# A change to a kernel

A Trainium2 kernel in raw Bass. Each change is traced through the code before it is run; then its result is given, and at the end why.

## The inputs

From the reference program:

~~~python
D_MODEL = 1024
BATCH = 1
SEQ = 256
DEPTH = 2
CHUNK = 64
Q_BLOCK = 128
CONV_WIDTH = 1024
CONV_GROUPS = 16
CONV_K = 3
MLA_HEADS = 16
QK_NOPE = 64
QK_ROPE = 32
V_DIM = 64
Q_LORA = 256
KV_LORA = 128
ROPE_THETA = 10000.0
N_BRANCH = 2
D_FF_DENSE = 2816
N_EXPERTS = 8
TOP_K = 2
D_FF_EXPERT = 1792
N_DENSE = (DEPTH + 1) // 2
N_MOE = DEPTH // 2
EPS = 1e-6
IN_SIZES = (CONV_WIDTH, CONV_WIDTH, CONV_WIDTH, Q_LORA, KV_LORA + QK_ROPE, N_BRANCH * D_MODEL)
IN_COLS = sum(IN_SIZES)
kernel_name = "hybrid_shortconv_mla_moe_trunk"
_drawn_inputs = setup_inputs
def setup_inputs(seed: int = 0) -> dict:
    key = jax.random.key(seed)
    ks = jax.random.split(key, 32)
    def nrm(k, shape, fan_in):
        return jax.random.normal(k, shape, jnp.float32) * (fan_in ** -0.5)
    def gain(k, shape):
        return 1.0 + 0.05 * jax.random.normal(k, shape, jnp.float32)
    x = jax.random.normal(ks[0], (BATCH, SEQ, D_MODEL), jnp.float32)
    offset = jax.random.randint(ks[1], (BATCH,), 0, 64, dtype=jnp.int32) * CHUNK
    positions = offset[:, None] + jnp.arange(SEQ, dtype=jnp.int32)[None, :]
    H = MLA_HEADS
    return {
        "x": x,
        "positions": positions,
        "norm_mix": gain(ks[2], (DEPTH, D_MODEL)),
        "w_in": nrm(ks[3], (DEPTH, D_MODEL, IN_COLS), D_MODEL),
        "b_gate": 0.02 * jax.random.normal(ks[4], (DEPTH, N_BRANCH * D_MODEL), jnp.float32),
        "conv_w": nrm(ks[5], (DEPTH, CONV_K, 1, CONV_WIDTH), CONV_K),
        "w_conv_out": nrm(ks[6], (DEPTH, CONV_WIDTH, D_MODEL), CONV_WIDTH),
        "norm_q": gain(ks[7], (DEPTH, Q_LORA)),
        "norm_kv": gain(ks[8], (DEPTH, KV_LORA)),
        "w_uq": nrm(ks[9], (DEPTH, Q_LORA, H * (QK_NOPE + QK_ROPE)), Q_LORA),
        "w_ukv": nrm(ks[10], (DEPTH, KV_LORA, H * (QK_NOPE + V_DIM)), KV_LORA),
        "w_attn_out": nrm(ks[11], (DEPTH, H * V_DIM, D_MODEL), H * V_DIM),
        "w_mix_out": nrm(ks[12], (DEPTH, D_MODEL, D_MODEL), D_MODEL),
        "norm_ffn": gain(ks[13], (DEPTH, D_MODEL)),
        "dense_w_gate": nrm(ks[14], (N_DENSE, D_MODEL, D_FF_DENSE), D_MODEL),
        "dense_w_up": nrm(ks[15], (N_DENSE, D_MODEL, D_FF_DENSE), D_MODEL),
        "dense_w_down": nrm(ks[16], (N_DENSE, D_FF_DENSE, D_MODEL), D_FF_DENSE),
        "router_w": nrm(ks[17], (N_MOE, D_MODEL, N_EXPERTS), D_MODEL),
        "moe_w_gate": nrm(ks[18], (N_MOE, N_EXPERTS, D_MODEL, D_FF_EXPERT), D_MODEL),
        "moe_w_up": nrm(ks[19], (N_MOE, N_EXPERTS, D_MODEL, D_FF_EXPERT), D_MODEL),
        "moe_w_down": nrm(ks[20], (N_MOE, N_EXPERTS, D_FF_EXPERT, D_MODEL), D_FF_EXPERT),
        "norm_final": gain(ks[21], (D_MODEL,)),
    }
def setup_inputs(seed=0):
    import zlib
    import numpy as np
    out = dict(_drawn_inputs(seed))
    spreads = {}
    factors = {'norm_q': 2.828, 'norm_kv': 3.466}
    for name, (base, spread) in spreads.items():
        noise = np.random.default_rng([zlib.crc32(name.encode()), seed]).standard_normal(out[name].shape)
        drawn = base * np.exp(spread * noise) if base else spread * noise
        out[name] = __import__('jax').numpy.asarray(drawn.astype(out[name].dtype))
    for name, factor in factors.items():
        out[name] = (out[name] * factor).astype(out[name].dtype)
    return out
~~~

## The kernel

This version passes the check below. Parts that the changes do not touch are left out, as marked.

~~~python
from contextlib import ExitStack
import concourse.bass as bass
import numpy as np
from concourse import mybir
F32 = mybir.dt.float32
F32R = mybir.dt.float32r
I32 = mybir.dt.int32
U32 = mybir.dt.uint32
ACT = mybir.ActivationFunctionType
ALU = mybir.AluOpType
AX = mybir.AxisListType.X
ds = bass.ds
P = 128
D = 1024
KC = D // P
S = 256
NT = S // P
DEPTH = 2
CHUNK = 64
CONV_K = 3
HEADS, NOPE, ROPE, VD = 16, 64, 32, 64
QK = NOPE + ROPE
RH = ROPE // 2
Q_LORA, KV_LORA = 256, 128
LAT = Q_LORA + KV_LORA + ROPE
LC = (Q_LORA + KV_LORA) // P
# ... lines 27 to 31 left out
NB = 512
HB = 256
HC = HB // P
SLOT = 2048
ROW = 2048
G_CHUNKS = ((0, 3), (3, 3), (6, 2))
COL_B, COL_C, COL_U, COL_LAT, COL_G = 0, D, 2 * D, 3 * D, 3 * D + LAT
BLK_LAT, BLK_CU, BLK_B, BLK_GATE0, BLK_UQ, BLK_UKV, BLK_CONV, BLK_GATE, BLK_CONV1, BLK_ATT, BLK_MIX, MIXER = (
    0, 1, 5, 7, 8, 9, 10, 11, 14, 15, 17, 19)
DENSE = F_DENSE // HB
MIX = (0, MIXER + DENSE)
FFN = (MIXER, 2 * MIXER + DENSE)
SLAB_SIZES = tuple(n * NB for _, n in G_CHUNKS)
LAT_SIZES = tuple(n * LAT for _, n in G_CHUNKS)
UQ_SIZES = (2 * NB,) * 3
UKV_SIZES = (2 * NB, NB, NB)
# ... lines 48 to 50 left out
def weight_slot(block, j):
    if isinstance(block, int) and (block >= MIX[1] or (block, j) == (MIX[1] - 1, 2)):
        return (j + 1) % 3
    return j
# ... lines 55 to 71 stand in the diff
GATE_CHUNKS = [0, 2, 3, 4, 6, 7, 8]
GATE_CHUNKS_LAST = [0, 2, 3, 4, 5, 6, 8]
HALF = F_EXPERT // 2
# ... lines 75 to 80 left out
GRANULES = [(r, k, n) for r in range(ROUNDS) for k in range(STEPS + 1) for n in range(GU_N + HK)
# ... lines 82 to 128 left out
def build_trunk(nc, x, positions, norm_mix, w_in, b_gate, conv_w, w_conv_out, norm_q, norm_kv, w_uq, w_ukv,
# ... lines 130 to 132 left out
    with ctx:
        sizeof = 4
        at = [(nc.sbuf_base + 31) // 32 * 32]
        def place(name, shape, dt=F32):
            t = nc.alloc_sbuf_tensor_at(name, shape, dt, offset=at[0])
            at[0] += (int(np.prod(shape[1:])) * sizeof + 31) // 32 * 32
            return t
        def regions(*groups):
            start, end, got = at[0], at[0], []
            for group in groups:
                at[0] = start
                got += [place(*t) for t in group]
                end = max(end, at[0])
            at[0] = end
            return got
        def sem(name):
            return ctx.enter_context(nc.semaphore(name))
        ident = place("ident", [P, P])
        cos = place("cos", [P, NT, RH])
        sin = place("sin", [P, NT, RH])
        COL_LAT_GAIN, COL_NORM = DEPTH * CONV_K * KC, DEPTH * (CONV_K * KC + LC)
# ... lines 154 to 169 left out
        raw, _, h_hi, h_lo = regions(
            [("raw", [P, 2, 3, SLOT])],
            [("raw_pad", [P, H_SLOTS[0], SLOT_W]), ("h_hi", [P, NT, D], F32R), ("h_lo", [P, NT, D], F32R)])
        w_hi = place("w_hi", [P, 3, SLOT], F32R)
        w_lo = place("w_lo", [P, 3, SLOT], F32R)
# ... lines 175 to 178 left out
        mixed, y_hi, y_lo = regions(
            [("mixed", [P, NT, D])],
            [("y_hi", [P, D], F32R), ("y_lo", [P, D], F32R)])
        gates, xn_hi, xn_lo, weighted_sum, hg = regions(
# ... lines 183 to 198 stand in the diff
             ("fold", [P, HALF], F32R),
             ("sel", [P, NT, 2 * P], F32R),
             ("selT", [P, 2, 2, S], F32R),
# ... lines 202 to 205 left out
             ("gate_sorted", [P, NT, EXPERTS]), ("slot_gate", [P, 2, 2])],
            [("early_pad", [P, 3, NT, D]), ("ang", [P, 4, NT, RH]), ("turns", [P, 4, NT, RH]), ("rowc", [NCOL, P]), ("row0", [KC, P]),
             ("pos_i", [P, NT], I32), ("posf", [P, NT]), ("freq", [P, RH])])
# ... lines 209 to 217 stand in the diff
        raw_slot = raw[:, :, :, :].rearrange("p a j (u n) -> p (a j u) n", n=SLOT_W)
        acc = proj[:, 1, :, :].rearrange("p t (c s) -> p (t c) s", s=S)
        hT = mixed[:, :, :].rearrange("p t (c s) -> p (t c) s", s=S)
        s_buf = mixed[:, 1, NB:NB + 3 * P]
# ... lines 222 to 228 stand in the diff
        y_of = ((y_hi, y_lo), (y1_hi, y1_lo))
        hT_small = [b[:, :].rearrange("p (c x s) -> p c x s", x=2, s=SMALL) for b in (hT_hi_buf, hT_lo_buf)]
# ... lines 231 to 237 stand in the diff
        raw_in = [sem(f"raw_in{j}") for j in range(3)]
        hi_made = [sem(f"hi_made{j}") for j in range(3)]
        lo_made = [sem(f"lo_made{j}") for j in range(3)]
        used = [sem(f"used{j}") for j in range(3)]
        h_in = [sem(f"h_in{u}") for u in range(2)]
        rows_in, gain_in, bias_in, router_in, pos_in = (sem(n) for n in (
            "rows_in", "gain_in", "bias_in", "router_in", "pos_in"))
        ident_made, consts_made, cols_tr, cols_made = (sem(n) for n in ("ident_made", "consts_made", "cols_tr", "cols_made"))
        row0_in, gain0_tr, gain0_made, first_hi, first_lo = (sem(n) for n in (
            "row0_in", "gain0_tr", "gain0_made", "first_hi", "first_lo"))
        first_in = [sem(f"first_in{c}") for c in range(KC)]
        first_tr, first_aT_hi, first_aT_lo = (sem(n) for n in ("first_tr", "first_aT_hi", "first_aT_lo"))
        sq_act, sq_dve, rstd_made = (sem(n) for n in ("sq_act", "sq_dve", "rstd_made"))
        tr_made, tr_hi, tr_lo = (sem(n) for n in ("tr_made", "tr_hi", "tr_lo"))
        out_made, act_out, dve_out = sem("out_made"), [sem("act_out0"), sem("act_out1")], [sem("dve_out0"), sem("dve_out1")]
        lat_squared, lat_rstd_made, lat_scaled, lat_tr, lat_hi, lat_lo = (sem(n) for n in (
            "lat_squared", "lat_rstd_made", "lat_scaled", "lat_tr", "lat_hi", "lat_lo"))
# ... lines 255 to 264 stand in the diff
        xn_hi_made, xn_lo_made, chosen_made, ranks_made, iota_made, flag_made, sel_made, x_hi_tr, x_lo_tr, x_hi_in, x_lo_in, selT_tr, selT_in, y_hi_made, y_lo_made, back_made = (
            sem(n) for n in ("xn_hi_made", "xn_lo_made", "chosen_made", "ranks_made", "iota_made", "flag_made", "sel_made", "x_hi_tr", "x_lo_tr",
                             "x_hi_in", "x_lo_in", "selT_tr", "selT_in", "y_hi_made", "y_lo_made", "back_made"))
        e_raw_in = [sem(f"e_raw_in{s}") for s in range(RAW_SLOTS)]
        e_hi_made, e_lo_made, e_used, e_silu_made, e_hid_made, e_hid_tr, e_hT_hi_made, e_hT_lo_made = (sem(n) for n in (
            "e_hi_made", "e_lo_made", "e_used", "e_silu_made", "e_hid_made", "e_hid_tr", "e_hT_hi_made", "e_hT_lo_made"))
        logits_made, lmax_made, lexp_made, rw_scaled, hT_act, hT_dve, ones_made, angle_made, sines_made = (sem(n) for n in (
            "logits_made", "lmax_made", "lexp_made", "rw_scaled", "hT_act", "hT_dve", "ones_made", "angle_made", "sines_made"))
        weighed, squared, var_made, weighted, scaled_act, scaled_dve, h_hi_made, h_lo_made, first_columns, order_made, gates_made, gate_tr, gate_in, e_fold_made, e_folded = (sem(n) for n in (
# ... lines 274 to 298 left out
        def tap_col(L, n, c):
            at_col = (L * CONV_K + n) * KC + c
            return cols[:, at_col:at_col + 1]
        def latent_gain_col(L, c):
            at_col = COL_LAT_GAIN + (2 * L + c if c < 2 else 2 * DEPTH + L)
# ... lines 304 to 306 left out
        def norm_gain_col(N, c):
            if N == 0:
                return gain0[:, c:c + 1]
            at_col = COL_NORM + (N % 2 * DEPTH + N // 2) * KC + c
            return cols[:, at_col:at_col + 1]
        def wait_out(eng, L, pair, t):
            if t == 0:
                eng.wait_ge(out_made, OUTS * L + 1 + pair + 1 - (2 if pair >= PAIR_CONV else 0))
            else:
                b, j = ((BLK_CU + pair, 2) if pair < PAIR_UQ else (BLK_UQ, pair - PAIR_UQ) if pair < PAIR_UKV else
                        (BLK_CONV + pair - PAIR_CONV, 2))
                eng.wait_ge(used[j], MIX[L] + b + 1)
        def kinds_apart(t):
            return t.rearrange("p (h x d) -> p x h d", x=2, d=VD)
        def kinds_first(t):
            return t.rearrange("p (x h d) -> p x h d", x=2, d=VD)
        def keys_bank(n):
# ... lines 324 to 329 stand in the diff
            if pair >= 2:
                wait_read(eng, L, pair - 2, t)
# ... lines 332 to 379 left out
        block = ctx.enter_context(nc.Block())
        @block.sync
        def _(sp):
            loaded_reg = sp.alloc_register("loaded")
            def load(b, j, first, parts, settled=False):
                at_span_start = isinstance(b, int) and b == first
                before = {FFN[0]: MIX[0], MIX[1]: FFN[0], FFN[1]: MIX[1]}.get(first) if at_span_start else first
                loaded = raw_value(b - 1, j, before) if settled or b >= 1 else None
                if not isinstance(b, int):
                    sp.reg_mov(loaded_reg, loaded)
                    loaded = sp.snap(loaded_reg)
                if settled or b >= 2:
                    sp.wait_ge(lo_made[j], b - 1)
                if settled or b >= 1:
                    sp.wait_ge(raw_in[j], loaded)
                for dst, src in parts:
                    sp.dma_start(dst, src).then_inc(raw_in[j], 16)
            def slot(b, j, n, width):
                return raw[:, b % 2, j, 0:n * width].rearrange("p (c n) -> p c n", n=width)
# ... lines 399 to 401 left out
            def chunks(w):
                return w.rearrange("(c p) n -> p c n", p=P)
# ... lines 404 to 420 left out
            for L in range(DEPTH):
                B = MIX[L]
                w_in_c = chunks(w_in[L])
                if L == 0:
                    for c, j, at_c in FIRST[2:]:
                        if c == 4:
                            input_half(1)
                        sp.dma_start(raw[:, 0, j, at_c * LAT:(at_c + 1) * LAT], w_in_c[:, c, COL_LAT:COL_LAT + LAT]).then_inc(
# ... lines 429 to 431 left out
                for s, col in enumerate((COL_C, COL_C + NB, COL_U, COL_U + NB, COL_B, COL_B + NB)):
                    slab(B + BLK_CU + s, B, w_in_c, col)
# ... lines 434 to 440 stand in the diff
                slab(B + BLK_CONV, B, chunks(w_conv_out[L]), 0)
                for g in range(1, 4):
# ... lines 443 to 450 left out
                else:
                    def expert_loads(r):
# ... lines 453 to 455 left out
                        for i in range(PER_ROUND * r, PER_ROUND * (r + 1)):
                            _, k, n = GRANULES[i]
# ... lines 458 to 486 left out
        def _(pool):
            links = [0]
            def link(ins):
                links[0] += 1
                ins.then_inc(pool_link, 1)
                pool.wait_ge(pool_link, links[0])
# ... lines 493 to 515 left out
            for L in range(DEPTH):
# ... lines 517 to 526 left out
                if L == 0:
                    pool.wait_ge(out_made, 3)
                    for t in range(NT):
# ... lines 530 to 538 stand in the diff
                    pool.iota(iota_i[:, :], pattern=[[1, ROUNDS * P]], base=1, channel_multiplier=0).then_inc(iota_made, 1)
                    link(pool.memset(ones[:, :], 1.0))
                    pool.affine_select(out=tri[:, :], in_=ones[:, :], compare_op=ALU.is_ge, fill=0.0, base=0,
# ... lines 542 to 554 left out
        def _(act):
            def hi(b, j, n, first, settled=False, by_kind=False):
                act.wait_ge(raw_in[j], raw_value(b, j, first))
                if settled or b >= 1:
                    reader, value = free_after(b, j) if isinstance(b, int) else (j, b)
                    act.wait_ge(used[reader], value)
                dst, src = w_hi[:, weight_slot(b, j), 0:n], raw[:, b % 2, j, 0:n]
                if by_kind:
                    dst, src = kinds_first(dst), kinds_apart(src)
                act.activation(dst, src, ACT.Copy).then_inc(hi_made[j], 1)
            def his(L, b):
                first = MIX[L] if b < MIXER else FFN[L]
# ... lines 567 to 583 left out
            def first_hi_of(b, first, part):
                cols_of = (slice(0, NB), slice(NB, SLAB_SIZES[0]))[part]
                act.wait_ge(raw_in[0], raw_value(b, 0, first))
                reader, value = free_after(b, 0)
                act.wait_ge(used[reader], value)
                act.activation(w_hi[:, weight_slot(b, 0), cols_of], raw[:, b % 2, 0, cols_of], ACT.Copy).then_inc((chunk_hi, hi_made[0])[part], 1)
            def values_in(L, c):
                act.wait_ge(used[2 * c], MIX[L] + BLK_UKV + 1)
# ... lines 592 to 600 stand in the diff
                    act.activation(dst(t), bank[2 * (pair % 2) + t][:, :], ACT.Copy,
                                   scale=rstd[2 * L][:, t:t + 1] if pair < PAIR_UQ else 1.0).then_inc(act_out[t], 1)
            def mixer(L):
# ... lines 604 to 649 left out
                for p in range(6):
# ... lines 651 to 664 left out
                    if p == 4:
                        for n in range(4):
                            act.wait_ge(z_tr, 4 * L + n + 1)
                            act.activation(zT[:, 2 * n:2 * n + 2, :], bank[B_T + n][:, :].rearrange("p (c s) -> p c s", s=S),
                                           ACT.Copy).then_inc(z_in, 1)
                hi(B + BLK_GATE0, 2, SLAB_SIZES[2], B)
                hi(B + BLK_UQ, 0, UQ_SIZES[0], B)
                for n in range(4):
                    act.wait_ge(prod_made, 4 * L + n + 1)
# ... lines 674 to 683 stand in the diff
                for j in (1, 2):
                    hi(B + BLK_CONV, j, SLAB_SIZES[j], B)
                values_in(L, 1)
# ... lines 687 to 693 stand in the diff
                    act.wait_ge(p_tr, HEADS * L + n - 1)
                    if n >= 4:
                        act.wait_ge(o_made, head_pairs(L, n // 2 - 1))
                    act.activation(pT[n % 2], bank[B_PT][:, 0:3 * P], ACT.Copy).then_inc(p_in, 1)
                def attended_hi(banks):
                    act.wait_ge(used[2], B + BLK_GATE + 3)
                    for n in banks:
# ... lines 701 to 711 stand in the diff
                        act.wait_ge(max_made, 2 * (HEADS * L + n))
                        if n >= 2:
                            act.wait_ge(p_tr, HEADS * L + n - 1)
                        act.activation(p_buf[:, 0:P], s_buf[:, 0:P], ACT.Exp, bias=neg_max[:, 0:1], scale=-1.0,
                                       accum_out=row_sum[:, 0:1]).then_inc(p_made, 1)
                        act.activation(p_buf[:, P:3 * P], s_buf[:, P:3 * P], ACT.Exp, bias=neg_max[:, 1:2], scale=-1.0,
                                       accum_out=row_sum[:, 1:2]).then_inc(p_made, 1)
# ... lines 719 to 877 left out
            def experts(r):
# ... lines 879 to 914 left out
                for i in range(PER_ROUND * r, PER_ROUND * (r + 1), 2):
                    for x in (i, i + 1):
# ... lines 917 to 922 left out
                        _, k, n = GRANULES[x]
# ... lines 924 to 942 left out
        def _(dve):
            links = [0]
            def link(*ins):
                for i in ins:
                    links[0] += 1
                    i.then_inc(dve_link, 1)
                dve.wait_ge(dve_link, links[0])
            def lo(b, j, n, by_kind=False):
                s = weight_slot(b, j)
                dve.wait_ge(hi_made[j], b + 1)
                dst, src, high = w_lo[:, s, 0:n], raw[:, b % 2, j, 0:n], w_hi[:, s, 0:n].bitcast(F32)
                if by_kind:
                    dst, src, high = kinds_first(dst), kinds_apart(src), kinds_first(high)
                dve.tensor_tensor(dst, src, high, ALU.subtract).then_inc(lo_made[j], 1)
            def first_lo_of(b, turn, part):
                cols_of = (slice(0, NB), slice(NB, SLAB_SIZES[0]))[part]
                dve.wait_ge((chunk_hi, hi_made[0])[part], (turn, b + 1)[part])
                s = weight_slot(b, 0)
# ... lines 961 to 969 stand in the diff
            def square_tile(N):
                wait_residual(dve, N)
# ... lines 972 to 1006 left out
            def heads_of(t, d):
                return t.rearrange("p (h d) -> p h d", d=d)
# ... lines 1009 to 1037 left out
            def mixer(L):
# ... lines 1039 to 1091 left out
                for p in range(6):
# ... lines 1093 to 1097 left out
                    if p == 1:
                        for c in range(LC):
                            dve.wait_ge(lat_hi, LC * L + (2 if c < 2 else 3))
                            dve.scalar_tensor_tensor(out=lT_lo[:, c, :], in0=bank[B_LT + c // 2][:, c % 2 * S:(c % 2 + 1) * S],
                                                     scalar=latent_gain_col(L, c),
# ... lines 1103 to 1109 stand in the diff
                            dve.tensor_tensor(proj[:, 0, t, :], proj[:, 0, t, :], proj[:, 1, t, :], ALU.mult).then_inc(z_made, 1)
                    if p == 4:
                        dve.wait_ge(z_in, 4 * L + 4)
# ... lines 1113 to 1122 left out
                for n in range(4):
                    part = acc[:, 2 * n:2 * n + 2, :]
                    dve.wait_ge(b_tr, 4 * L + n + 1)
                    dve.tensor_tensor(part, part, bank[B_T + n][:, :].rearrange("p (c s) -> p c s", s=S), ALU.mult).then_inc(prod_made, 1)
# ... lines 1127 to 1129 left out
                    dve.tensor_tensor(bT_lo[:, 2 * n:2 * n + 2, :], part, bT_hi[:, 2 * n:2 * n + 2, :].bitcast(F32),
                                      ALU.subtract).then_inc(prod_lo, 1)
                lo(B + BLK_UQ, 1, UQ_SIZES[1])
# ... lines 1133 to 1140 stand in the diff
                first_lo_of(B + BLK_CONV, L + 2, 1)
                move_keys(L, 2)
                move_keys(L, 3)
                for j in (1, 2):
# ... lines 1145 to 1151 stand in the diff
                        dve.wait_ge(heads_ready, 4 * L + 2)
                    link(dve.tensor_tensor(r[0], q1, c_b, ALU.mult), dve.tensor_tensor(r[1], q2, s_b, ALU.mult),
                         dve.tensor_tensor(r[2], q1, s_b, ALU.mult), dve.tensor_tensor(r[3], q2, c_b, ALU.mult))
# ... lines 1155 to 1160 stand in the diff
                        link(dve.reciprocal(row_inv, row_sum))
                        dve.tensor_scalar(p_buf[:, 0:P], p_buf[:, 0:P], row_inv[:, 0:1], None, ALU.mult).then_inc(p_scaled, 1)
# ... lines 1163 to 1168 left out
                    if 1 <= n <= HEADS:
                        dve.wait_ge(s_made, HEADS * L + n)
# ... lines 1171 to 1177 stand in the diff
                        dve.wait_ge(o_made, head_pairs(L, n // 2 - 1))
                        dve.tensor_copy(oT[:, n // 2 - 2, :], bank[B_O][:, 0:S]).then_inc(o_in, 1)
# ... lines 1180 to 1279 left out
            first = COL_NORM + (DEPTH + 1) * KC
# ... lines 1281 to 1392 left out
            def experts(r):
# ... lines 1394 to 1428 left out
                for i in range(PER_ROUND * r, PER_ROUND * (r + 1)):
                    _, k, n = GRANULES[i]
# ... lines 1431 to 1449 left out
        def _(pe):
            def product(dst, x_hi, x_lo, b_hi, b_lo, start, stop):
                pe.matmul(dst, x_hi, b_hi, start=start, stop=False)
                pe.matmul(dst, x_hi, b_lo, start=False, stop=False)
                return pe.matmul(dst, x_lo, b_hi, start=False, stop=stop)
            def tile(m, c, t):
                return m[:, c, t * P:(t + 1) * P]
            def w(L, j, c, n, width, m):
                return m[:, weight_slot(MIX[L], j), c * width:c * width + n]
            def slab(L, b, pair, x_hi, x_lo, use=None, after_granule_0=None, first_chunk=0):
                for j, (c0, nc_) in enumerate(G_CHUNKS):
# ... lines 1461 to 1466 left out
                    order = [(c, t) for c in range(nc_) for t in range(NT)] if by_chunk else [
# ... lines 1468 to 1505 left out
            def ukv(m, L, j, what):
                n = UKV_SIZES[j] // 2
                return m[:, weight_slot(MIX[L], j), what * n:(what + 1) * n]
            def values(L, t, c, j, cols_of):
# ... lines 1510 to 1520 stand in the diff
                    pe.wait_ge(row0_in, 16)
                    pe.transpose(bank[7][:, 0:KC], row0[:, :], ident[0:KC, 0:KC]).then_inc(gain0_tr, 1)
                    transpose_input(0)
                    keep_busy(B_LAT + 1, 8)
                for j, (c0, nc_) in enumerate(G_CHUNKS):
                    if L:
                        pe.wait_ge(lo_made[j], MIX[L] + BLK_LAT + 1)
# ... lines 1528 to 1573 left out
                def transpose_b():
                    for t in range(NT):
                        wait_read(pe, L, PAIR_B + 1, t)
# ... lines 1577 to 1603 stand in the diff
                        last = values(L, t, 1, j, slice((j - 1) * HB, j * HB))
# ... lines 1605 to 1610 stand in the diff
                        b, s = BLK_GATE + g, n % GATE_SLOTS
                        for c in range(*(GATE_CHUNKS_LAST if g == 2 else GATE_CHUNKS)[s:s + 2]):
                            j = c // 3
                            if c % 3 == 0:
                                pe.wait_ge(lo_made[j], MIX[L] + b + 1)
                            for t in range(NT):
                                if c == 0:
                                    wait_pair_free(pe, L, PAIR_GATE + g, t)
                                last = product(bank[2 * ((PAIR_GATE + g) % 2) + t][:, :], tile(aT_hi, c, t), tile(aT_lo, c, t),
                                               w(L, j, c % 3, NB, NB, w_hi), w(L, j, c % 3, NB, NB, w_lo), c == 0, c == KC - 1)
                                if c == KC - 1 and t == 0:
# ... lines 1622 to 1647 stand in the diff
                        if n >= 3:
                            pe.wait_ge(p_in, HEADS * L + n - 2)
                        for m in range(3):
                            last = pe.transpose(bank[B_PT][:, m * P:(m + 1) * P], p_buf[:, m * P:(m + 1) * P], ident[:, :])
                        last.then_inc(p_tr, 1)
                    if n >= 4 and n % 2 == 0:
                        j = n // 2 - 2
                        pe.wait_ge(p_in, HEADS * L + n - 2)
                        pe.wait_ge(o_in, head_pairs(L, j))
                        for kt, keys_part, cols_of in ((0, slice(0, S), slice(0, S)), (1, slice(S, 3 * P), slice(P, S))):
                            for x in range(2):
                                last = pe.matmul(bank[B_O][x * VD:(x + 1) * VD, cols_of], v[:, kt, (2 * j + x) * VD:(2 * j + x + 1) * VD],
                                                 pT[x][:, keys_part], start=kt == 0, stop=kt == 1, skip_group_check=True)
# ... lines 1661 to 1667 stand in the diff
                        transpose_tokens(src, tr_made, (u,))
                    return transposes
# ... lines 1670 to 1674 left out
            def gate_up(F, fb, j, between_tiles=None):
                pe.wait_ge(lo_made[j], F + 1)
# ... lines 1677 to 1947 left out
~~~

## The check

Each version is built for the chip and then run in the instruction-level simulator with its race detector on. The run must end, and the outputs must be finite and agree with the reference within bounds. A version can fail by a data race, a semaphore race, a deadlock, NaN or inf, wrong values, a read of memory that it has not written, or a refusal by the build. The simulator fills memory that was never written with NaN and refuses most reads of bytes that still belong to an earlier tile.

## Change 1, to the kernel above

~~~diff
--- before.py
+++ after.py
@@ -55,17 +55,18 @@
 def free_after(block, j):
     return {(MIX[1] - 1, 2): (0, MIX[1]), (MIX[1], 0): (1, MIX[1]), (MIX[1], 1): (2, MIX[1] - 1)}.get((block, j), (j, block))
 def raw_value(block, j, first):
+    paired = (0 if first == MIX[0] else 2 if first == FFN[1] else 1) + (first in MIX and block >= first + BLK_UQ)
     if j == 2:
-        return 16 * (block + 1)
+        return 16 * (block + 1) + 16 * paired
     doubled = {MIX[0]: 0, FFN[0]: 0, MIX[1]: DENSE, FFN[1]: DENSE}[first]
-    return 16 * (first + doubled) + (32 if first in FFN else 16) * (block - first + 1)
+    return 16 * (first + doubled + paired) + (32 if first in FFN else 16) * (block - first + 1)
 GRANULE_AHEAD = {6 * g + s: (BLK_GATE + g + 1, j) for g in range(2) for s, j in ((2, 0), (4, 1), (6, 2))}
 GRANULE_AHEAD.update({14: (BLK_CONV1, 0), HEADS + 2: (BLK_CONV1, 1)})
 LOW_PART_AT = {6 * g + s: (BLK_GATE + g + 1, j) for g in range(2) for s, j in ((3, 0), (6, 1), (7, 2))}
 LOW_PART_AT.update({HEADS + 1: (BLK_CONV1, 0), HEADS + 2: (BLK_CONV1, 1)})
 BIAS_AT = {8: 1, 14: 2}
 PAIR_CU, PAIR_B, PAIR_GATE0, PAIR_UQ, PAIR_UKV, PAIR_CONV, PAIR_GATE, PAIR_CONV1, PAIR_ATT, PAIR_MIX, PAIRS = (
-    0, 4, 6, 7, 10, 12, 13, 16, 17, 19, 21)
+    0, 4, 6, 7, 8, 10, 11, 14, 15, 17, 19)
 GATE_BLK = (BLK_GATE0, BLK_GATE, BLK_GATE + 1, BLK_GATE + 2)
 GATE_PAIR = (PAIR_GATE0, PAIR_GATE, PAIR_GATE + 1, PAIR_GATE + 2)
 GATE_SLOTS = 6
@@ -183,16 +184,16 @@
             [("gates", [P, NT, 2 * D])],
             [("xn_hi", [P, NT, D], F32R), ("xn_lo", [P, NT, D], F32R)],
             [("weighted_sum", [P, NT, D]), ("hg", [P, NT, D])])
-        xs, lT_hi, lT_lo, y1_hi, y1_lo = regions(
+        xs, lT_hi, lT_lo, rope_k2, y1_hi, y1_lo = regions(
             [("xs", [P, NT, D])],
-            [("lT_hi", [P, LC, S], F32R), ("lT_lo", [P, LC, S], F32R)],
+            [("lT_hi", [P, LC, S], F32R), ("lT_lo", [P, LC, S], F32R), ("rope_k2", [P, 2, S])],
             [("y1_hi", [P, D], F32R), ("y1_lo", [P, D], F32R)])
         bT_hi, bT_lo, w_hi_more, w_lo_more = regions(
             [("bT_hi", [P, KC, S], F32R), ("bT_lo", [P, KC, S], F32R)],
             [("w_hi_more", [P, 2, SLOT_W], F32R), ("w_lo_more", [P, 2, SLOT_W], F32R)])
-        (proj, zT, q, kT, v, sg_buf, hid_buf, hT_hi_buf, hT_lo_buf, rt, fold, sel, selT, slot_no, token_slot, chosen, tri, ones, tri_r, ones_r, counts, flag, iota_i, shift, ident_r, key, key_base, top, order, rank_of, moved, slot_sorted, gate_sorted, slot_gate, _, ang, turns, rowc, row0, pos_i, posf, freq) = regions(
+        (proj, zT, qT, kT, v, sg_buf, hid_buf, hT_hi_buf, hT_lo_buf, rt, fold, sel, selT, slot_no, token_slot, chosen, tri, ones, tri_r, ones_r, counts, flag, iota_i, shift, ident_r, key, key_base, top, order, rank_of, moved, slot_sorted, gate_sorted, slot_gate, _, ang, turns, rowc, row0, pos_i, posf, freq) = regions(
             [("proj", [P, 3, NT, D]), ("zT", [P, KC, S])],
-            [("q", [P, NT, HEADS * QK]), ("kT", [P, 3 * HEADS // 4, S]), ("v", [P, NT, HEADS * VD])],
+            [("qT", [P, 3 * HEADS // 4, S]), ("kT", [P, 3 * HEADS // 4, S]), ("v", [P, NT, HEADS * VD])],
             [("sg_buf", [P, HALF]), ("hid_buf", [P, HALF]),
              ("hT_hi_buf", [P, HALF], F32R), ("hT_lo_buf", [P, HALF], F32R),
              ("rt", [P, NT, 11, EXPERTS]),
@@ -209,9 +210,8 @@
         mask, p_buf, pT_even, gain = regions(
             [("mask", [P, 3 * P]), ("p_buf", [P, 3 * P]), ("pT_even", [P, 3 * P])],
             [("gain", [P, D])])
-        rope_k, k_rope, qT = regions(
-            [("rope_k", [P, 4, NT, RH]), ("k_rope", [P, NT, ROPE])],
-            [("qT", [P, S])])
+        rope_k = place("rope_k", [P, 4, NT, RH])
+        k_rope = place("k_rope", [P, NT, ROPE])
         sg, hid = (b[:, 0:NT * HB].rearrange("p (t n) -> p t n", n=HB) for b in (sg_buf, hid_buf))
         hT_hi, hT_lo = (b[:, 0:HC * S].rearrange("p (c s) -> p c s", s=S) for b in (hT_hi_buf, hT_lo_buf))
         hT_last_hi, hT_last_lo = selT[:, 0, :, :], selT[:, 1, :, :]
@@ -222,7 +222,8 @@
         pT = (pT_even[:, :], mixed[:, 0, NB:NB + 3 * P])
         oT = xs[:, :, :].rearrange("p t (c s) -> p (t c) s", s=S)
         kT_last = raw[:, 0, 2, SLAB_SIZES[2]:].rearrange("p (h s) -> p h s", s=S)
-        k_ropeT = raw[:, 1, 2, SLAB_SIZES[2]:SLAB_SIZES[2] + S]
+        qT_last = raw[:, 1, 2, SLAB_SIZES[2]:].rearrange("p (h s) -> p h s", s=S)
+        q_rope = mixed[:, 1, :].rearrange("p (t h d) -> p t h d", t=NT, d=ROPE)
         hi_slot, lo_slot = (
             [(b[:, :, :].rearrange("p j (u n) -> p (j u) n", n=SLOT_W), n) for n in (2, 3, 4, 5, 0, 1)] + [(more, 0), (more, 1)]
             for b, more in ((w_hi, w_hi_more), (w_lo, w_lo_more)))
@@ -231,7 +232,8 @@
         rope_t = mixed[:, 0, :].rearrange("p (n h d) -> p n h d", n=4, h=HEADS)
         assert at[0] <= nc.sbuf_usable_end, at[0] - nc.sbuf_usable_end
         bank = [ctx.enter_context(nc.psum_tensor(f"bank{i}", [P, NB], F32)) for i in range(8)]
-        B_QK, B_S, B_PT, B_O = 4, 5, 6, 7
+        B_S, B_PT, B_O = (4, 5), 6, 7
+        B_QR = (4, 5)
         B_T = 4
         T_FIRST, T_MIXER1 = (0, 1, 2, 3, 6, 7, 0, 1), (6, 7, 6, 7)
         B_LAT, B_LT = 4, 6
@@ -255,10 +257,10 @@
         z_made, z_tr, z_in, b_tr, prod_made, prod_hi, prod_lo = (sem(n) for n in (
             "z_made", "z_tr", "z_in", "b_tr", "prod_made", "prod_hi", "prod_lo"))
         chunk_hi, chunk_lo = sem("chunk_hi"), sem("chunk_lo")
-        keys_made, k_rope_made, k_rope_tr, k_rope_in, k_rope_spread = (sem(n) for n in (
-            "keys_made", "k_rope_made", "k_rope_tr", "k_rope_in", "k_rope_spread"))
-        heads_ready, keys_moved, keys_in, q_tr, q_in, s_made, max_made, p_made, p_tr, p_in, o_made, o_in = (sem(n) for n in (
-            "heads_ready", "keys_moved", "keys_in", "q_tr", "q_in", "s_made", "max_made", "p_made", "p_tr", "p_in", "o_made", "o_in"))
+        qk_made, k_rope_made, k_rope_tr, k_rope_in, k_rope_spread = (sem(n) for n in (
+            "qk_made", "k_rope_made", "k_rope_tr", "k_rope_in", "k_rope_spread"))
+        heads_ready, qk_act, qk_dve, q_tr, s_made, max_made, p_made, p_tr, p_in, o_made, o_in = (sem(n) for n in (
+            "heads_ready", "qk_act", "qk_dve", "q_tr", "s_made", "max_made", "p_made", "p_tr", "p_in", "o_made", "o_in"))
         p_scaled, gate_made, m_made = (sem(n) for n in ("p_scaled", "gate_made", "m_made"))
         gu_made, silu_made, hid_made, hid_tr, hT_hi_made, hT_lo_made, h_new = (sem(n) for n in (
             "gu_made", "silu_made", "hid_made", "hid_tr", "hT_hi_made", "hT_lo_made", "h_new"))
@@ -324,6 +326,21 @@
             return bank[B_T + n]
         def keys_of(n):
             return kT_last if n == 3 else kT[:, 4 * n:4 * n + 4, :]
+        def queries_of(n):
+            return qT_last if n == 3 else qT[:, 4 * n:4 * n + 4, :]
+        def wait_queries(eng, L, n):
+            if n % 2 == 0:
+                eng.wait_ge(qk_made, 6 * L + n // 2 + 1)
+            else:
+                eng.wait_ge(used[1 + n // 2], MIX[L] + BLK_UQ + 1)
+        def keys_count(L, n):
+            return 6 * L + 2 + n + 1
+        def queries_in(L, n):
+            return 12 * L + n + 1
+        def keys_in(L, n):
+            return 12 * L + 4 + n + 1
+        def rotary_in(L, n):
+            return 12 * L + 8 + n + 1
         def values_of(t, c):
             return v[:, t, c * NB:(c + 1) * NB]
         def wait_pair_free(eng, L, pair, t):
@@ -434,7 +451,10 @@
                 slab(B + BLK_GATE0, B, w_in_c, COL_G)
                 for j in range(3):
                     b = B + BLK_UQ
-                    load(b, j, B, [(slot(b, j, 2, NB), chunks(w_uq[L])[:, :, j * NB:(j + 1) * NB])])
+                    heads_uq = chunks(w_uq[L]).rearrange("p c (h d) -> p c h d", d=QK)
+                    part = heads_uq[:, :, :, NOPE:QK] if j == 0 else heads_uq[:, :, (j - 1) * HEADS // 2:j * HEADS // 2, 0:NOPE]
+                    dst = slot(b, j, 2, NB).rearrange("p c (h d) -> p c h d", d=part.shape[3])
+                    load(b, j, B, [(dst[:, c], part[:, c]) for c in range(2)])
                 for j, (c0, n) in enumerate(((0, 2), (2, 1), (3, 1))):
                     b = B + BLK_UKV
                     load(b, j, B, [(raw[:, b % 2, j, 0:n * NB], w_ukv[L][:, c0 * NB:(c0 + n) * NB])])
@@ -530,9 +550,15 @@
                         pool.dma_start(gates[:, t, :], b_gate[0].partition_broadcast(P)).then_inc(bias_in, 16)
                 pool.wait_ge(prod_lo, 4 * (L + 1))
                 pool.wait_ge(k_rope_in, L + 1)
+                for n in range(4):
+                    last = pool.memset(rope_k2[n * ROPE:(n + 1) * ROPE, 1 - n % 2, :], 0.0)
+                link(last)
                 for dst in (kT, kT_last):
-                    pool.tensor_copy(dst[NOPE:QK, :, :], k_ropeT[NOPE:QK, :].unsqueeze(1).to_broadcast(
-                        [ROPE, dst.shape[1], S])).then_inc(k_rope_spread, 1)
+                    groups = dst[:, :, :].rearrange("p (b y x) s -> p x b y s", y=2, x=2)
+                    for x, rows in ((0, slice(NOPE, P)), (1, slice(0, NOPE))):
+                        for b in range(dst.shape[1] // 4):
+                            last = pool.tensor_copy(groups[rows, x, b], rope_k2[rows, :, :])
+                last.then_inc(k_rope_spread, 1)
                 pool.wait_ge(o_made, head_pairs(L + 1, 0))
                 if L == 1:
                     pool.dma_start(gain[:, :], norm_ffn[1].partition_broadcast(P)).then_inc(gain_in, 16)
@@ -592,9 +618,21 @@
                 for t in range(NT):
                     act.activation(values_of(t, c), bank[2 * ((PAIR_UKV + c) % 2) + t][:, :], ACT.Copy).then_inc(act_out[t], 1)
             def even_keys_in(L, n):
-                act.wait_ge(keys_moved, 4 * L + n + 1)
+                act.wait_ge(qk_made, keys_count(L, n))
                 act.activation(keys_of(n)[0:NOPE, 0:4:2, :], keys_bank(n)[0:NOPE, :].rearrange("p (h s) -> p h s", s=S),
-                               ACT.Copy).then_inc(keys_in, 1)
+                               ACT.Copy).then_inc(qk_act, 1)
+            def even_queries_in(L, n):
+                wait_queries(act, L, n)
+                act.activation(queries_of(n)[0:NOPE, 0:4:2, :], keys_bank(n)[0:NOPE, :].rearrange("p (h s) -> p h s", s=S),
+                               ACT.Copy).then_inc(qk_act, 1)
+            def rotary_queries_in(L):
+                for t in range(NT):
+                    wait_out(act, L, PAIR_UQ, t)
+                    for x in range(2):
+                        last = act.activation(q_rope[:, t, :, :].rearrange("p (b x y) d -> p x b y d", y=2, x=2)[:, 1 - x],
+                                              bank[2 * (PAIR_UQ % 2) + t][:, :].rearrange("p (b y x d) -> p x b y d", y=2, x=2, d=ROPE)[:, x],
+                                              ACT.Copy)
+                    last.then_inc(act_out[t], 1)
             def out_copy(L, pair, dst):
                 for t in range(NT):
                     wait_out(act, L, pair, t)
@@ -674,10 +712,16 @@
                     act.activation(bT_hi[:, 2 * n:2 * n + 2, :], acc[:, 2 * n:2 * n + 2, :], ACT.Copy).then_inc(prod_hi, 1)
                 for j in (1, 2):
                     hi(B + BLK_UQ, j, UQ_SIZES[j], B)
+                act.wait_ge(lat_lo, LC * (L + 1))
+                rotary_queries_in(L)
+                hi(B + BLK_UKV, 0, UKV_SIZES[0], B, by_kind=True)
                 act.wait_ge(prod_lo, 4 * (L + 1))
-                for j in range(3):
-                    hi(B + BLK_UKV, j, UKV_SIZES[j], B, by_kind=True)
-                    out_copy(L, PAIR_UQ + j, lambda t: q[:, t, j * NB:(j + 1) * NB])
+                even_queries_in(L, 0)
+                even_queries_in(L, 1)
+                hi(B + BLK_UKV, 1, UKV_SIZES[1], B, by_kind=True)
+                even_queries_in(L, 2)
+                even_queries_in(L, 3)
+                hi(B + BLK_UKV, 2, UKV_SIZES[2], B, by_kind=True)
                 first_hi_of(B + BLK_CONV, B, 0)
                 first_hi_of(B + BLK_CONV, B, 1)
                 values_in(L, 0)
@@ -687,7 +731,11 @@
                 for n in range(4):
                     even_keys_in(L, n)
                 his(L, BLK_GATE)
-                act.wait_ge(heads_ready, 4 * (L + 1))
+                for n in range(4):
+                    act.wait_ge(q_tr, 4 * L + n + 1)
+                    act.activation(queries_of(n)[0:NOPE, 1:4:2, :],
+                                   bank[B_QR[n // 2]][0:NOPE, n % 2 * S:(n % 2 + 1) * S].unsqueeze(1).to_broadcast([NOPE, 2, S]),
+                                   ACT.Copy).then_inc(qk_act, 1)
                 out_copy(L, PAIR_CONV, lambda t: mixed[:, t, 0:NB])
                 act.activation(small[:, 60:61], ident[:, 0:1], ACT.Exp)
                 def transposed_p_in(n):
@@ -701,11 +749,6 @@
                         act.wait_ge(o_in, head_pairs(L, 2 * n + 2))
                         act.activation(aT_hi[:, 2 * n:2 * n + 2, :], oT[:, 2 * n:2 * n + 2, :], ACT.Copy).then_inc(tr_hi, 1)
                 for n in range(HEADS + 3):
-                    if n < HEADS:
-                        act.wait_ge(q_tr, HEADS * L + n + 1)
-                        if n:
-                            act.wait_ge(s_made, HEADS * L + n)
-                        act.activation(qT[0:QK, :], bank[B_QK][0:QK, 0:S], ACT.Copy).then_inc(q_in, 1)
                     if n == HEADS:
                         transposed_p_in(n)
                     if 1 <= n <= HEADS:
@@ -961,9 +1004,13 @@
                 dve.tensor_tensor(w_lo[:, s, cols_of], raw[:, b % 2, 0, cols_of], w_hi[:, s, cols_of].bitcast(F32),
                                   ALU.subtract).then_inc((chunk_lo, lo_made[0])[part], 1)
             def move_keys(L, n):
-                dve.wait_ge(keys_made, 4 * L + n + 1)
-                dve.tensor_copy(keys_of(n)[0:NOPE, 1:4:2, :],
-                                keys_bank(n)[NOPE:2 * NOPE, :].rearrange("p (h s) -> p h s", s=S)).then_inc(keys_moved, 1)
+                dve.wait_ge(qk_made, keys_count(L, n))
+                dve.tensor_copy(keys_of(n)[NOPE:2 * NOPE, 1:4:2, :],
+                                keys_bank(n)[NOPE:2 * NOPE, :].rearrange("p (h s) -> p h s", s=S)).then_inc(qk_dve, 1)
+            def odd_queries_in(L, n):
+                wait_queries(dve, L, n)
+                dve.tensor_copy(queries_of(n)[NOPE:2 * NOPE, 1:4:2, :],
+                                keys_bank(n)[NOPE:2 * NOPE, :].rearrange("p (h s) -> p h s", s=S)).then_inc(qk_dve, 1)
             def los(L, b):
                 for j in range(3 if b < MIXER else 2):
                     lo(MIX[L] + b, j, mixer_sizes(b)[j])
@@ -1103,7 +1150,9 @@
                                                      in1=lT_hi[:, c, :].bitcast(F32), op0=ALU.mult,
                                                      op1=ALU.subtract).then_inc(lat_lo, 1)
                         dve.wait_ge(k_rope_tr, L + 1)
-                        dve.tensor_copy(k_ropeT[NOPE:QK, :], bank[B_LT + 1][0:ROPE, S:2 * S]).then_inc(k_rope_in, 1)
+                        for n in range(4):
+                            last = dve.tensor_copy(rope_k2[n * ROPE:(n + 1) * ROPE, n % 2, :], bank[B_LT + 1][0:ROPE, S:2 * S])
+                        last.then_inc(k_rope_in, 1)
                     if p == 3:
                         for t in range(NT):
                             wait_read(dve, L, PAIR_B - 1, t)
@@ -1133,8 +1182,13 @@
                 dve.wait_ge(bias_in, 32 * (L + 1))
                 add_bias(0)
                 lo(B + BLK_UQ, 2, UQ_SIZES[2])
-                for j in range(3):
-                    lo(B + BLK_UKV, j, UKV_SIZES[j], True)
+                lo(B + BLK_UKV, 0, UKV_SIZES[0], True)
+                odd_queries_in(L, 0)
+                odd_queries_in(L, 1)
+                lo(B + BLK_UKV, 1, UKV_SIZES[1], True)
+                odd_queries_in(L, 2)
+                odd_queries_in(L, 3)
+                lo(B + BLK_UKV, 2, UKV_SIZES[2], True)
                 move_keys(L, 0)
                 move_keys(L, 1)
                 first_lo_of(B + BLK_CONV, L + 2, 0)
@@ -1145,7 +1199,7 @@
                     lo(B + BLK_CONV, j, SLAB_SIZES[j])
                 for t in range(NT):
                     wait_read(dve, L, PAIR_UKV - 1, t)
-                    q1, q2 = heads_of(q[:, t, :], QK)[:, :, NOPE:NOPE + RH], heads_of(q[:, t, :], QK)[:, :, NOPE + RH:]
+                    q1, q2 = q_rope[:, t, :, 0:RH], q_rope[:, t, :, RH:]
                     c_b, s_b = (m[:, t, :].unsqueeze(1).to_broadcast([P, HEADS, RH]) for m in (cos, sin))
                     r = [rope_t[:, n, :, :] for n in range(4)]
                     if t:
@@ -1155,6 +1209,11 @@
                     dve.tensor_tensor(q1, r[0], r[1], ALU.subtract).then_inc(heads_ready, 1)
                     dve.tensor_tensor(q2, r[2], r[3], ALU.add).then_inc(heads_ready, 1)
                 los(L, BLK_GATE)
+                for n in range(4):
+                    dve.wait_ge(q_tr, 4 * L + n + 1)
+                    dve.tensor_copy(queries_of(n)[NOPE:2 * NOPE, 0:4:2, :],
+                                    bank[B_QR[n // 2]][NOPE:2 * NOPE, n % 2 * S:(n % 2 + 1) * S].unsqueeze(1).to_broadcast(
+                                        [NOPE, 2, S])).then_inc(qk_dve, 1)
                 for n in range(HEADS + 3):
                     if 2 <= n <= HEADS + 1:
                         dve.wait_ge(p_made, 2 * (HEADS * L + n - 1))
@@ -1171,7 +1230,7 @@
                         if n >= 2:
                             dve.wait_ge(p_made, 2 * (HEADS * L + n - 1))
                         for t, keys_part in enumerate((slice(0, P), slice(P, 3 * P))):
-                            dve.tensor_tensor_reduce(out=s_buf[:, keys_part], in0=bank[B_S][:, keys_part], in1=mask[:, keys_part],
+                            dve.tensor_tensor_reduce(out=s_buf[:, keys_part], in0=bank[B_S[n % 2]][:, keys_part], in1=mask[:, keys_part],
                                                      scale=-SCALE, scalar=-MASKED, op0=ALU.add, op1=ALU.min,
                                                      accum_out=neg_max[:, t:t + 1]).then_inc(max_made, 1)
                     if n >= 4 and n % 2 == 0:
@@ -1510,11 +1569,30 @@
                 dst = bank[2 * ((PAIR_UKV + c) % 2) + t][:, cols_of]
                 return product(dst, tile(lT_hi, 2, t), tile(lT_lo, 2, t), ukv(w_hi, L, j, 1), ukv(w_lo, L, j, 1), True, True)
             def keys(L, n, j, first):
+                pe.wait_ge(qk_act, queries_in(L, n))
+                pe.wait_ge(qk_dve, queries_in(L, n))
                 for x in range(2):
                     pair = slice((first + x) * P, (first + x + 1) * P)
                     last = product(keys_bank(n)[:, x * S:(x + 1) * S], ukv(w_hi, L, j, 0)[:, pair], ukv(w_lo, L, j, 0)[:, pair],
                                    lT_hi[:, 2, :], lT_lo[:, 2, :], True, True)
                 return last
+            def queries(L, n, j):
+                for x in range(2):
+                    for c in range(2):
+                        at_col = c * NB + (n % 2 * 2 + x) * P
+                        pair, s = slice(at_col, at_col + P), weight_slot(MIX[L], j)
+                        last = product(keys_bank(n)[:, x * S:(x + 1) * S], w_hi[:, s, pair], w_lo[:, s, pair],
+                                       lT_hi[:, c, :], lT_lo[:, c, :], c == 0, c == 1)
+                return last
+            def transpose_rotary(L):
+                pe.wait_ge(heads_ready, 4 * (L + 1))
+                pe.wait_ge(qk_act, keys_in(L, 3))
+                pe.wait_ge(qk_dve, keys_in(L, 3))
+                for n in range(4):
+                    for t in range(NT):
+                        last = pe.transpose(bank[B_QR[n // 2]][:, n % 2 * S + t * P:n % 2 * S + (t + 1) * P],
+                                            q_rope[:, t, 4 * n:4 * n + 4, :].rearrange("p h d -> p (h d)"), ident[:, :])
+                    last.then_inc(q_tr, 1)
             def mixer(L):
                 if L == 0:
                     keep_busy(B_LAT + 1, 18)
@@ -1577,27 +1655,30 @@
                     pe.wait_ge(z_in, 4 * (L + 1))
                     transpose_tokens(lambda t: proj[:, 2, t, :], b_tr)
                 slab(L, BLK_GATE0, PAIR_GATE0, aT_hi, aT_lo, after_granule_0=transpose_b)
-                for j in range(3):
+                pe.wait_ge(lo_made[0], MIX[L] + BLK_UQ + 1)
+                for t in range(NT):
+                    wait_pair_free(pe, L, PAIR_UQ, t)
+                    for c in range(2):
+                        last = product(bank[2 * (PAIR_UQ % 2) + t][:, :], tile(lT_hi, c, t), tile(lT_lo, c, t),
+                                       w(L, 0, c, NB, NB, w_hi), w(L, 0, c, NB, NB, w_lo), c == 0, c == 1)
+                    if t == 0:
+                        last.then_inc(out_made, 1)
+                last.then_inc(used[0], 1)
+                pe.wait_ge(prod_made, 4 * (L + 1))
+                for j in (1, 2):
                     pe.wait_ge(lo_made[j], MIX[L] + BLK_UQ + 1)
-                    for t in range(NT):
-                        wait_pair_free(pe, L, PAIR_UQ + j, t)
-                        for c in range(2):
-                            last = product(bank[2 * ((PAIR_UQ + j) % 2) + t][:, :], tile(lT_hi, c, t), tile(lT_lo, c, t),
-                                           w(L, j, c, NB, NB, w_hi), w(L, j, c, NB, NB, w_lo), c == 0, c == 1)
-                        if t == 0:
-                            last.then_inc(out_made, 1)
-                    last.then_inc(used[j], 1)
+                    queries(L, 2 * j - 2, j).then_inc(qk_made, 1)
+                    queries(L, 2 * j - 1, j).then_inc(used[j], 1)
                 pe.wait_ge(lo_made[0], MIX[L] + BLK_UKV + 1)
-                pe.wait_ge(prod_made, 4 * (L + 1))
                 for n in range(2):
-                    keys(L, n, 0, 2 * n).then_inc(keys_made, 1)
+                    keys(L, n, 0, 2 * n).then_inc(qk_made, 1)
                 for t in range(NT):
                     wait_pair_free(pe, L, PAIR_UKV, t)
                     last = values(L, t, 0, 0, slice(0, NB))
                 last.then_inc(used[0], 1)
                 for j in (1, 2):
                     pe.wait_ge(lo_made[j], MIX[L] + BLK_UKV + 1)
-                    keys(L, j + 1, j, 0).then_inc(keys_made, 1)
+                    keys(L, j + 1, j, 0).then_inc(qk_made, 1)
                     for t in range(NT):
                         if j == 1:
                             wait_pair_free(pe, L, PAIR_UKV + 1, t)
@@ -1605,6 +1686,7 @@
                     last.then_inc(used[j], 1)
                 pe.wait_ge(prod_lo, 4 * (L + 1))
                 slab(L, BLK_CONV, PAIR_CONV, bT_hi, bT_lo, first_chunk=L + 2)
+                transpose_rotary(L)
                 for n in range(HEADS + 3):
                     if n < 3 * GATE_SLOTS:
                         g = n // GATE_SLOTS
@@ -1622,26 +1704,19 @@
                                     last.then_inc(out_made, 1)
                             if c in (2, 5, 7):
                                 last.then_inc(used[j], 1)
-                    if n < HEADS:
-                        if n == 0:
-                            pe.wait_ge(heads_ready, 4 * (L + 1))
-                            pe.wait_ge(keys_in, 4 * (L + 1))
-                        else:
-                            pe.wait_ge(q_in, HEADS * L + n)
-                        for t in range(NT):
-                            last = pe.transpose(bank[B_QK][0:QK, t * P:(t + 1) * P], q[:, t, n * QK:(n + 1) * QK], ident[:, :])
-                        last.then_inc(q_tr, 1)
                     if 1 <= n <= HEADS:
                         if n == 1:
-                            pe.wait_ge(k_rope_spread, 2 * (L + 1))
+                            pe.wait_ge(k_rope_spread, L + 1)
                             for t in range(NT):
                                 wait_read(pe, L, PAIR_UKV + 1, t)
-                        pe.wait_ge(q_in, HEADS * L + n)
-                        if n >= 2:
-                            pe.wait_ge(max_made, 2 * (HEADS * L + n - 1))
+                        if n == 1:
+                            pe.wait_ge(qk_act, rotary_in(L, 3))
+                            pe.wait_ge(qk_dve, rotary_in(L, 3))
+                        if n >= 3:
+                            pe.wait_ge(max_made, 2 * (HEADS * L + n - 2))
                         for t in range(NT):
-                            last = pe.matmul(bank[B_S][:, t * P:(2 * t + 1) * P], qT[0:QK, t * P:(t + 1) * P],
-                                             keys_of((n - 1) // 4)[0:QK, (n - 1) % 4, 0:(t + 1) * P], start=True, stop=True)
+                            last = pe.matmul(bank[B_S[n % 2]][:, t * P:(2 * t + 1) * P], queries_of((n - 1) // 4)[:, (n - 1) % 4, t * P:(t + 1) * P],
+                                             keys_of((n - 1) // 4)[:, (n - 1) % 4, 0:(t + 1) * P], start=True, stop=True)
                         last.then_inc(s_made, 1)
                     if 2 <= n <= HEADS + 1:
                         pe.wait_ge(p_scaled, 2 * (HEADS * L + n - 1))
@@ -1661,7 +1736,6 @@
                         last.then_inc(o_made, 1)
                 def half(src, u, sem_ready, value):
                     def transposes():
-                        pe.wait_ge(q_in, HEADS * (L + 1))
                         pe.wait_ge(max_made, 2 * HEADS * (L + 1))
                         pe.wait_ge(o_in, head_pairs(L + 1, 0))
                         pe.wait_ge(sem_ready, value)
~~~

### Trace

1. Hunks in order.
- `raw_value`: adds `paired`, 16 more per mixer once BLK_UQ loads. PAIR_* are renumbered, with UQ now one pair (7).
- Regions: `rope_k2` joins lT; `q` becomes `qT [P,12,S]`; the old `qT` goes; `rope_k` and `k_rope` are placed alone.
- Views: `qT_last` is in raw (1,2) and `q_rope` in `mixed[:,1]`. B_S=(4,5), B_QR=(4,5).
- Semaphores: `qk_made`, `qk_act`, `qk_dve`; `q_tr` now counts 4 per layer.
- Load: w_uq is split into rotary and nope parts, two DMAs per slot.
- Pool: zeroes half of `rope_k2` and spreads it into kT.
- ACT and DVE: query copies, rotary copies, key copies, and 4 broadcast copies from B_QR.
- PE: `queries`, `transpose_rotary`, full-height score matmuls; the `q_in` waits go.

2. Load counts. BLK_UQ=8 and MIX=(0,30). For L=0, block 8, j=0: 16*(0+0+1)+16*9=160, which is 8 earlier loads plus two DMAs = 10*16. For j=2: 16*9+16=160. FFN[0] gets paired 1, MIX[1] 1 and then 2, FFN[1] 2. `load` for block 9 waits on `raw_value(8)`=160, so both DMAs are inside the count. Each DMA is [P,16,32] or [P,8,64], 512 columns. The counts agree.

3. Space. `q` was 2*1536=3072 floats and `qT` is 12*256=3072. lT 1536 plus rope_k2 512 equals xs 2048. The last region shrinks from 256 to 192 floats. No growth.

4. Pairs. UQ=7 uses banks 2,3. `wait_out` t=1 gives `(BLK_UQ, 0)`, used[0] >= MIX+9, which PE raises after the rotary product. CONV=10 matches block 10, and the two UKV pairs still have no out_made. `wait_read` and OUTS are in left-out lines and are not judged. UKV+1=9 waits on pair 7, read by `rotary_queries_in`, with one act_out per t.

5. Head layout. Source head 4b+2y+x goes to position 4b+2(1-x)+y, so group rows after the transpose are: 0-31 head 1, 32-63 head 3, 64-95 head 0, 96-127 head 2. `rope_k2` rows n*32 hold k in plane n%2 and zero in the other. Even heads take rows 64:128, plane y: head 0 has k at 64-95, head 2 at 96-127. Odd heads take rows 0:64: head 1 at 0-31, head 3 at 32-63. The extra query rows meet zeros, so every dot product is right, and all 128 rows of both operands are written.

6. Could `queries` pick wrong columns? Granule n has at_col = c*512+(n%2*2+x)*128; for n=3, x=1, c=1 that is 896..1023 of 1024. Output rows 0:64 are the even head and 64:128 the odd head, matching both copies.

7. Counts. qk_made per layer is 2 queries + 4 keys = 6, and `keys_count` gives 6L+3..6L+6. qk_act and qk_dve get 4+4+4=12. `wait_queries` n=1 uses used[1], n=3 used[2], both raised by `queries(...).then_inc(used[j])`. k_rope_spread rises once per layer and PE asks L+1.

8. Deadlock. PE rotary product -> ACT `rotary_queries_in` -> `hi(UKV,0)` -> DVE `lo(UKV,0)` -> both take queries 0,1 -> UKV 1 -> queries 2,3 -> UKV 2. PE needs only lo_made UQ and prod_made for all queries, then qk for keys. Before `transpose_rotary`, ACT's even keys and DVE's moved keys and rope need the rotary product, values and keys, done by PE earlier. ACT's `his(GATE)` needs CONV used, which precedes the transposes. No printed cycle.

9. Overwrites. qT covers proj[0] and half of acc. ACT waits on `prod_lo`; DVE read acc after `prod_hi`, and its `qk_made` wait follows those reads, since PE first waits for `lo_made[1]` of UQ, which DVE raises after them; z was read before `z_in`. `out_copy(PAIR_CONV)` overwrites `mixed[:,1,0:512]`, q_rope for t=0; ACT has waited for q_tr 4L+4, so PE has read it. s_buf covers q_rope t=1 and follows s_made, after the transposes. Earlier hidden users of mixed are not printed, beyond ACT's `lat_lo` wait. qT_last lies in raw (1,2) above 1024; mixer slabs at j=2 reach 1024 at most. FFN block 19 waits for lo of block 17, after attention. The expert loads' waits are left out. rope_k2 versus oT chunks 6,7: Pool's spread -> PE -> s_made closes it.

10. Pool. The memsets precede `link(last)`, and each core later reads only its own partitions, so the core-to-core warning is not met. Starts 0, 32, 64 and 96 with 32 rows are quadrant starts. DVE's 32-row copies already moved rows in the passing code.

11. PSUM banks 4..7 in the query and key copies. ACT reads `keys_bank(n)[0:NOPE]` and DVE reads `keys_bank(n)[NOPE:2*NOPE]`. Both waits are now on the same qk_made or used value, and the former order through `keys_moved` is gone. The readers now run unordered in one bank. The Trainium skill's PSUM page puts collisions per bank and 32-partition quadrant; quadrants 0,1 against 2,3 run clean. Under that rule it stands; under a whole-bank rule it would not.

12. Banks 4,5 in `transpose_rotary`. For n=0, PE writes bank 4 columns 0:256 and raises q_tr to 4L+1. With no wait it issues n=1 into bank 4 columns 256:512, all 128 partitions. ACT after `q_tr >= 4L+1` reads `bank[B_QR[0]][0:NOPE, 0:256]`, and DVE reads rows 64:128 of the same bank. Question: does anything order those reads against the n=1 transposes? PE's only waits stand before the loop, and the readers wait only for n=0's count. Nothing orders them. Quadrants 0..3 are shared between the PE write and the two reads. The same holds for n=2 and n=3 in bank 5. The columns are disjoint, but the same page says a different address in the same bank and quadrant still collides, and asks for guarding by bank.

13. Does timing hide it? ACT first converts the GATE slabs and DVE their low parts, so both may come late, after all eight transposes. That is likelihood, not an order: no semaphore forces either to be late. In other printed spots a bank is handed over whole: `s_made` after both t, `p_tr` after three transposes, keys after both x, and `lat_hi` waited to 2 for c<2.

14. Scores. n=1 uses bank 5 and n=2 bank 4, after rotary_in(3) on both readers. n>=3 waits on max_made for n-2, the last reader of that bank. `half` loses q_in, but max_made 2*HEADS*(L+1) covers bank 4.

15. Values, counts, space and waits check out. The open fault is the PSUM bank shared by PE writes and ACT/DVE reads within `q_tr`, with step 11's dropped order as a second place should the bank be the unit; step 11 would be met first. The forecast is an unordered bank access. The remaining doubt is that a detector going by bytes, or by actual overlap in time, would let both through.

Verdict before the run: it fails with a data race (chance of passing: 40 in 100).

### Result

The version failed with a data race.

~~~text
PsumBankConflict: PSUM bank conflict (core 0): Activation READ(bank4) and the earlier PE WRITE(bank4) both use PSUM bank 4, partitions 0-31, and nothing orders them: the earlier instruction is PE instruction #622 and engine Activation is only synchronized with PE instructions through #620.
Prior Instruction I-13605 :  PE Matmult out=[dt.float32@bank4_set+384:[[512, 128], [1, 128]]] in=[dt.float32@ident_49_set:[[128, 128], [1, 128]], dt.float32@mixed_66_set+1664:[[2048, 128], [1, 128]]] start_tensor_calc=True stop_tensor_calc=True is_transpose=True tile_size=(128, 128) tile_position=(0, 0)  update:S[q_tr]++1
Current Instruction I-5729 : ACT Activation wait:S[q_tr]>=1 out=[dt.float32@qT_86_set+256:[[3072, 64], [512, 2], [1, 256]]] in=[dt.float32@bank4_set:[[512, 64], [0, 2], [1, 256]], 0, 1, 0] func=ActivationFunctionType.Copy  update:S[qk_act]++1
~~~

## Trying a fix

Step 12 found it: Activation, waiting for `q_tr` >= 1, reads bank 4 while PE #622, writing from column 384, is the last n=1 transpose. #620 ends n=0. Both readers must wait for their bank's second group, 4L+2 or 4L+4; DVE's twin wait has the same slip.

~~~diff
--- before.py
+++ after.py
@@ -733,5 +733,5 @@
                 his(L, BLK_GATE)
                 for n in range(4):
-                    act.wait_ge(q_tr, 4 * L + n + 1)
+                    act.wait_ge(q_tr, 4 * L + n // 2 * 2 + 2)
                     act.activation(queries_of(n)[0:NOPE, 1:4:2, :],
                                    bank[B_QR[n // 2]][0:NOPE, n % 2 * S:(n % 2 + 1) * S].unsqueeze(1).to_broadcast([NOPE, 2, S]),
@@ -1211,5 +1211,5 @@
                 los(L, BLK_GATE)
                 for n in range(4):
-                    dve.wait_ge(q_tr, 4 * L + n + 1)
+                    dve.wait_ge(q_tr, 4 * L + n // 2 * 2 + 2)
                     dve.tensor_copy(queries_of(n)[NOPE:2 * NOPE, 0:4:2, :],
                                     bank[B_QR[n // 2]][NOPE:2 * NOPE, n % 2 * S:(n % 2 + 1) * S].unsqueeze(1).to_broadcast(
~~~

The copies for n=0 and n=1 now follow every transpose into bank 4, and those for n=2 and n=3 every one into bank 5. PE issues all eight without waiting inside the loop, so no cycle arises, and no count or space changes. ACT and DVE still read one bank together, but in different quadrants. What remains is a fault hidden behind this one, in layer 1's counts or the left-out users of `mixed` and `raw`; a pass is likelier. Chance of passing: 80 in 100.

The patched version passed the check.

The pass bears out the cause: once both readers wait for their whole bank, the check finds no conflict, in layer 1 either, which answers the forecast's doubt. The patch cures the fault; the patched version was not run on a chip. It gives up only the overlap of a bank's first copies with its second group of transposes, the overlap that was the fault. The DVE hunk was not tested alone. The printed code shows no other place.

## Why change 1 failed

The deciding rule is on the PSUM page of the Trainium skill: accesses by two engines to one bank and 32-partition quadrant must be ordered, disjoint columns included. Before the change `q_tr` rose after both transposes of a head, and PE waited for `q_in` before the next head's, so bank and copy alternated. A chip would be harmed whenever the accesses overlap in time: the page gives PSUM_COLLISION and mostly wrong data for the reader.

The trace in hindsight. The forecast was right. Step 12 decided it, with the right loop, banks and counts.
Step 10 is false: "each core later reads only its own partitions". Each memset starts at its own `n * ROPE`, and cores are counted from there, so cores 0 and 1 write all four blocks. The copy of rows 64:128 gives rows 96-127 to cores 2 and 3. What closes it is `link(last)`: the four memsets run in order on those two cores, and Pool waits for the last.
The result settles the doubts of steps 11 and 15. Accesses to disjoint columns were flagged for want of an order, so bytes do not decide, and the patched version keeps step 11's unordered ACT and DVE reads in different quadrants.
Step 4 (`wait_read`) and step 9 (expert loads, other users of `mixed`) rested on left-out lines.

To carry over. When a change packs several PE outputs into one PSUM bank and signals each separately, check that each PE write to that bank is ordered, before or after, against every access of another engine to the same bank and quadrants, even where the columns are disjoint.
